# A change to a kernel

A Trainium2 kernel in raw Bass. Each change is traced through the code before it is run; then its result is given, and at the end why.

## The inputs

From the reference program:

~~~python
D_MODEL = 1024
BATCH = 1
SEQ = 1024
DEPTH = 1
DEC_BATCH = 8
DEC_SEQ = 8
PAST_LEN = 8192
PAGE_SIZE = 128
EPS = 1e-6
CONV_W = 4
LRU_WIDTH = D_MODEL
LRU_BLOCKS = 16
LRU_BLOCK = LRU_WIDTH // LRU_BLOCKS
LRU_C = 8.0
GLA_HEADS = 4
GLA_DK = D_MODEL // (2 * GLA_HEADS)
GLA_DV = D_MODEL // GLA_HEADS
GLA_RANK = 16
GLA_TAU = 16.0
GLA_CHUNK = 64
SSD_HEADS = 16
SSD_HEADDIM = D_MODEL // SSD_HEADS
SSD_WIDTH = SSD_HEADS * SSD_HEADDIM
SSD_GROUPS = 2
SSD_STATE = 64
SSD_CHUNK = 64
SSD_CONV_CH = SSD_WIDTH + 2 * SSD_GROUPS * SSD_STATE
MEM_TOKENS = 256
XA_HEADS = 4
XA_HD = D_MODEL // XA_HEADS
D_FF = 256 * (-(-(8 * D_MODEL) // (3 * 256)))
N_BRANCH = 3
IN_SIZES = (LRU_WIDTH, LRU_WIDTH,
            GLA_HEADS * GLA_DK, GLA_HEADS * GLA_DK, GLA_HEADS * GLA_DV, GLA_HEADS * GLA_DV, GLA_RANK,
            SSD_WIDTH, SSD_CONV_CH, SSD_HEADS,
            N_BRANCH * D_MODEL)
N_IN = sum(IN_SIZES)
kernel_name = 'hybrid_lru_gla_ssd_decoder_step'
~~~

The reference program's inputs, by name, type and shape:

~~~text
x_prompt: float32 [1, 1024, 1024]
x_sample: float32 [8, 8, 1024]
mem_prompt: float32 [1, 256, 1024]
state_lru_h: float32 [1, 8, 1024]
state_lru_conv: float32 [1, 8, 3, 1024]
state_gla_S: float32 [1, 8, 4, 128, 256]
state_ssd_h: float32 [1, 8, 16, 64, 64]
state_ssd_conv: float32 [1, 8, 3, 1280]
cache_mem_k: float32 [1, 8, 256, 4, 256]
cache_mem_v: float32 [1, 8, 256, 4, 256]
norm_mix: float32 [1, 1024]
w_in: float32 [1, 1024, 10528]
lru_conv_w: float32 [1, 4, 1024]
lru_conv_b: float32 [1, 1024]
lru_wa: float32 [1, 16, 64, 64]
lru_ba: float32 [1, 1024]
lru_wx: float32 [1, 16, 64, 64]
lru_bx: float32 [1, 1024]
lru_lambda: float32 [1, 1024]
w_lru_out: float32 [1, 1024, 1024]
gla_w_alpha: float32 [1, 16, 512]
gla_b_alpha: float32 [1, 512]
gla_norm: float32 [1, 256]
w_gla_out: float32 [1, 1024, 1024]
ssd_conv_w: float32 [1, 4, 1280]
ssd_conv_b: float32 [1, 1280]
ssd_dt_bias: float32 [1, 16]
ssd_a_log: float32 [1, 16]
ssd_d: float32 [1, 16]
ssd_norm: float32 [1, 1024]
w_ssd_out: float32 [1, 1024, 1024]
w_mix_out: float32 [1, 1024, 1024]
norm_xattn: float32 [1, 1024]
norm_mem: float32 [1, 1024]
w_xq: float32 [1, 1024, 1024]
w_xk: float32 [1, 1024, 1024]
w_xv: float32 [1, 1024, 1024]
w_xo: float32 [1, 1024, 1024]
norm_ffn: float32 [1, 1024]
w_ffn_gate: float32 [1, 1024, 2816]
w_ffn_up: float32 [1, 1024, 2816]
w_ffn_down: float32 [1, 2816, 1024]
norm_final: float32 [1024]
~~~

## The kernel

This version passes the check below. Parts that the changes do not touch are left out, as marked.

~~~python
from contextlib import ExitStack
import concourse.bass as bass
from concourse import mybir
F32 = mybir.dt.float32
F32R = mybir.dt.float32r
ALU = mybir.AluOpType
ACT = mybir.ActivationFunctionType
AX_X = mybir.AxisListType.X
P = 128
D = 1024
DT = D // P
LP = 1024
NB = 8
LS = 8
TS = NB * LS
T = LP + TS
TT = LP // P
GROUPS = [(0, 384), (384, 384), (768, 320)]
# ... lines 19 to 25 left out
M = 256
XH, XD = 4, 256
PAIRS = NB // 2
MEM_JOBS = [(kind, t) for kind in ("mk", "mv") for t in range(DT)]
MEM_BEHIND = [f"ob2_{t}" for t in range(2, DT - 1)] + [f"mx{t}" for t in range(DT)] + [f"xq{t}" for t in range(1, 4)]
MEM_JOB = dict(zip(MEM_BEHIND, MEM_JOBS))
FF = 2816
FT = FF // P
FC = FT // 2
# ... lines 35 to 40 stand in the diff
R_NMIX, R_NX, R_NFFN, R_NFIN, R_NMEM, R_NSSD, R_GLA, NROW = 40, 41, 42, 43, 44, 45, 46, 47
Q_CONV, Q_CW, Q_CB, QROW = 0, 24, 28, 29
def gap_parts(b, tiles, gaps):
    parts, steps = {}, 3 * DT
    todo = [(t, g) for t in tiles for g in range(len(GROUPS))]
    at = 0
    for gap, n in gaps:
        parts[gap] = []
        while n:
            m = min(n, steps - at)
            parts[gap].append((f"og{b}_{todo[0][0]}", *todo[0], at, at + m))
            at, n = at + m, n - m
            if at == steps:
                at = 0
# ... lines 55 to 78 left out
def plan():
# ... lines 80 to 85 left out
        for name, t, g, first, end in GAPS[key]:
# ... lines 87 to 92 left out
    def use(tiles, *names, n=len(GROUPS)):
        for name in names:
            banks(name, n)
        if len(tiles) == 2 and len(w) % SLOTS == SLOTS - 1:
            tiles = tiles[::-1]
        w.extend((*tile, f"{names[-1]}:{n - 1}") for tile in tiles)
# ... lines 99 to 190 left out
    for c in range(TT):
# ... lines 192 to 200 left out
        if 1 <= c <= PAIRS:
            banks(f"so{c - 1}", 1)
# ... lines 203 to 216 stand in the diff
            jobs.append(f"fd{FC - 1}_{t}:{g}")
# ... lines 218 to 222 left out
WLIST, JOBS = plan()
RING = 6
JOB, _uses, _turn = {}, [0] * RING, 0
for _name in JOBS:
    _bank = OWN_BANK.get(_name, _turn)
    if _name not in OWN_BANK:
        _turn = (_turn + 1) % RING
    JOB[_name] = (_bank, _uses[_bank])
    _uses[_bank] += 1
# ... lines 232 to 237 stand in the diff
    I, O = ins, outs
    ctx = ExitStack()
    with ctx:
        def sb(name, shape, dt=F32):
            return ctx.enter_context(nc.sbuf_tensor(name, shape, dt))
        def sem(name):
            return ctx.enter_context(nc.semaphore(name))
# ... lines 245 to 251 stand in the diff
        Hh = at("Hh", [P, DT, T], F32R, 0)
        Hl = at("Hl", [P, DT, T], F32R, HALF)
        Yh = at("Yh", [P, DT, T], F32R, 2 * HALF)
# ... lines 255 to 260 stand in the diff
        MNl = at("MNl", [P, DT, M], F32R, 4 * HALF - 4 * DT * M)
        MAh = at("MAh", [P, DT, M], F32R, 4 * (DT - 2) * T)
        MAl = at("MAl", [P, DT, M], F32R, HALF + 4 * (DT - 2) * T)
        Q = at("Q", [P, DT, T], F32, 3 * HALF)
        Fh = at("Fh", [P, 2, 2, T], F32R, 3 * HALF)
        Fl = at("Fl", [P, 2, 2, T], F32R, 3 * HALF + 16 * T)
        Wh = at("Wh", [P, SLOTS, DT, P], F32R, 4 * HALF + 4 * SLOTS * DT * P)
        Wr = at("Wr", [P, SLOTS, DT, P], F32, 4 * HALF)
        Wl = at("Wl", [P, SLOTS, DT, P], F32R, 4 * HALF)
        WK = sb("WK", [P, 8 * WT])
# ... lines 271 to 279 left out
        YT = sb("YT", [P, T // 2])
        rmask = YT[:].bitcast(mybir.dt.bfloat16)
        PV = sb("PV", [P, DT, NROW])
# ... lines 283 to 288 left out
        NSC = sb("NSC", [P, DT])
# ... lines 290 to 292 left out
        def wk(i, n=WT, off=0):
            return WK[:, i * WT + off:i * WT + off + n]
        PS = ctx.enter_context(nc.psum_tensor("PS", [P, RING, 512], F32))
# ... lines 296 to 341 left out
        KVh = at("KVh", [P, DT, T], F32, 0)
        KVl = at("KVl", [P, DT, T], F32, HALF)
# ... lines 344 to 353 left out
        for _which, _b, _i, _ in KV_LOADS:
            _loads[_i] += 1
            KV_AT[_which, _b] = (_i, 32 * _loads[_i])
        def KV(i):
            col = M * (1 + i // 2)
# ... lines 359 to 366 left out
            return wk(c % 2, D).rearrange("p (k t) -> p k t", k=DT)
# ... lines 368 to 377 stand in the diff
            return wk(1)[:, 0:T] if t % 2 == 0 else YA[:, min(t + 2, DT - 1)]
# ... lines 379 to 390 left out
        ps_ready = [sem(f"ps_ready{i}") for i in range(RING)]
        ps_free = [sem(f"ps_free{i}") for i in range(RING)]
        w_loaded = [sem(f"w_loaded{i}") for i in range(SLOTS)]
        w_split = sem("w_split")
        w_hi = sem("w_hi")
# ... lines 396 to 400 left out
        stored = sem("stored")
        pack_cols = sem("pack_cols")
# ... lines 403 to 408 stand in the diff
        def read(eng, name):
            i, n = JOB[name]
            eng.wait_ge(ps_free[i], n + 1)
        def free_bank(eng, name):
            i, n = JOB[name]
            if n:
                eng.wait_ge(ps_free[i], n)
        def branch_done(eng, b):
            if b == 0:
                eng.wait_ge(S("y_lo"), DT)
            elif b == 1:
                eng.wait_ge(S("gy_lo"), GH)
# ... lines 421 to 426 left out
        def gate_stored(eng, b, t):
# ... lines 428 to 430 left out
            for i in range(2):
                eng.wait_ge(S(f"m_put{i}"), 16 * (GATE_PUTS[2] + (3 * t + 4 - i) // 2))
        def gla_state_in(eng, h, b):
            eng.wait_ge(S(f"sb_in{b % 4}"), 16 * (h * 2 + b // 4 + 1))
        def bank(name):
            return PS[:, JOB[name][0]]
        def done(ins, name):
            ins.then_inc(ps_ready[JOB[name][0]], 1)
        def freed(ins, name):
            ins.then_inc(ps_free[JOB[name][0]], 1)
        n_stores = [0]
        sems = {}
        def S(name):
# ... lines 444 to 449 stand in the diff
            return ap.unsqueeze(2).broadcast_to([ap.shape[0], ap.shape[1], n])
# ... lines 451 to 454 left out
        def _(sp):
            src = {"in": "w_in", "lru_out": "w_lru_out", "gla_out": "w_gla_out", "ssd_out": "w_ssd_out",
                   "mix": "w_mix_out", "xk": "w_xk", "xv": "w_xv", "xq": "w_xq", "xo": "w_xo",
                   "fg": "w_ffn_gate", "fu": "w_ffn_up"}
            def first_vectors():
                sp.wait_ge(packs_zero, 2)
                for row, name, n in ((R_CW, "lru_conv_w", CW), (R_CB, "lru_conv_b", 1), (R_BA, "lru_ba", 1),
# ... lines 462 to 464 left out
                    src = I[name][0] if n > 1 else I[name]
# ... lines 466 to 481 left out
                for c in range(3, TT + 1):
                    sp.wait_ge(S("x_scaled"), c - 2)
                    sp.dma_start(XS(c)[0:P if c < TT else TS], x_rows(c)).then_inc(S(f"x_in{c % 3}"), 16)
            def load_caches():
                ready(sp, f"xq{DT - 1}:2")
                for which, b, i, free in KV_LOADS:
                    if free:
                        ready(sp, free)
# ... lines 490 to 499 stand in the diff
                    ready(sp, f"sw{PAIRS - 1}:0")
                if kind == "fd":
                    c, half = col
                    tile = I["w_ffn_down"][0, 2 * c * P:(2 * c + 2) * P, half * 512:half * 512 + 512]
                    dst = Wr[:, n % SLOTS].rearrange("p (k a) m -> p k (a m)", k=2)
                    sp.dma_start(dst, tile.rearrange("(k p) m -> p k m", p=P)).then_inc(w_loaded[n % SLOTS], 16)
                elif kind == "lowdt":
                    for i, start in enumerate((C_LOW, C_DT)):
                        tile = I["w_in"][0, :, start:start + 64]
                        ins = sp.dma_start(Wr[:, n % SLOTS, :, 64 * i:64 * i + 64], tile.rearrange("(k p) m -> p k m", p=P))
                        ins.then_inc(w_loaded[n % SLOTS] if i else S("dt_in"), 16)
# ... lines 511 to 516 stand in the diff
                read(sp, f"yt{c}:1")
                sp.dma_start(y, Out(c)).then_inc(S("out"), 16)
            sp.wait_ge(S("out"), 16 * (TT + 1))
        @block.gpsimd
        def _(pool):
            chain = [0]
            def link(ins):
                chain[0] += 1
                ins.then_inc(masks, 1)
                pool.wait_ge(masks, chain[0])
# ... lines 527 to 553 left out
            splits = [0]
            def split_to(end):
                for n in range(splits[0], min(end, NW)):
# ... lines 557 to 564 stand in the diff
            split_to(FIRST_W["in", C_Z + 7 * P] + 1 + SLOTS)
            def weight_x(q, part=None):
                c, g = divmod(q, 2)
# ... lines 568 to 598 left out
            split_to(w0 + DT)
            pool.wait_ge(S("wx2"), 2)
            weight_x(q, "skip")
# ... lines 602 to 607 stand in the diff
            def project_group(name, w, g, Rh, Rl, last=True):
                t0, n = GROUPS[g]
# ... lines 610 to 617 left out
            def fill(gap):
                for name, t, g, first, end in GAPS[gap]:
# ... lines 620 to 624 left out
                    for s in range(first, end):
                        L, R = ((Wh, Hh), (Wh, Hl), (Wl, Hh))[s % 3]
# ... lines 627 to 630 left out
            def project(name, w, Rh, Rl):
                pe.wait_ge(w_split, w + 1)
                for g in range(len(GROUPS)):
                    project_group(name, w, g, Rh, Rl)
            def project_by_tile(names, w, by_tile, between={}):
                pe.wait_ge(w_split, w + 2)
                for name in names:
                    for g in range(len(GROUPS)):
                        free_bank(pe, f"{name}:{g}")
                for k in range(DT):
                    if k in between:
                        between[k]()
                    pe.wait_ge(S(by_tile[0]), by_tile[1] + k + 1)
                    for j, name in enumerate(names):
                        for i, (L, R) in enumerate(((Wh, Hh), (Wh, Hl), (Wl, Hh))):
                            for g, (t0, n) in enumerate(GROUPS):
                                mm = pe.matmul(bank(f"{name}:{g}")[:, 0:n], L[:, (w + j) % SLOTS, k, :],
                                               R[:, k, t0:t0 + n], start=(k == 0 and i == 0),
                                               stop=(k == DT - 1 and i == 2))
                                if k == DT - 1 and i == 2:
                                    done(mm, f"{name}:{g}")
# ... lines 652 to 680 left out
            def turn(out, in_, n):
                return pe.transpose(out, in_, ident[0:n, 0:n])
# ... lines 683 to 774 left out
            for h in range(GH):
                A = [YA[:, i] for i in (2 * h, 2 * h + 1, DT + 2 * h, DT + 2 * h + 1)]
# ... lines 777 to 1064 left out
                if t in (1, 3):
                    turn_kv(f"kt{t // 2}", KT_m[:, 2 * t - 2:2 * t + 2], f"mk{2 * t + 1}")
# ... lines 1067 to 1073 stand in the diff
                        .then_inc(S("nrm_mm"), 1)
            project_by_tile(("xq0", "xq1"), FIRST_W["xq", 0], ("nrm_lo", 0),
                            {3: lambda: sum_norm(0, (0, 1)), 5: lambda: sum_norm(0, (2,))})
# ... lines 1077 to 1168 left out
            for c in range(TT):
# ... lines 1170 to 1184 left out
                if 1 <= c <= PAIRS:
                    turn_sample_out(c - 1)
# ... lines 1187 to 1200 stand in the diff
                        mm = pe.matmul(bank(f"{name}:{g}")[:, 0:n], lhsT, R[:, e % 2, k, t0:t0 + n],
                                       start=(k == 0 and i == 0), stop=(k == 1 and i == 2))
                done(mm, f"{name}:{g}")
            def turn_result(c):
                n = P if c < TT else TS
                name = f"yt{c}"
                read(pe, f"fd{FC - 1}_{DT - 1}:{c // 3}")
# ... lines 1208 to 1229 stand in the diff
                    if (g, t) in LAST:
# ... lines 1231 to 1234 left out
        def _(act):
            chain = [0]
            def link(ins):
                chain[0] += 1
                ins.then_inc(act_chain, 1)
                act.wait_ge(act_chain, chain[0])
# ... lines 1241 to 1455 left out
            for h in range(GH):
                A = [YA[:, i] for i in (2 * h, 2 * h + 1, DT + 2 * h, DT + 2 * h + 1)]
# ... lines 1458 to 1762 left out
            def square(i, k):
                if k >= 3:
                    act.wait_ge(S("nrm_sum"), NSUM * i + k - 2)
                if k < DT - 1:
                    act.activation(wk(4 + k % 2)[:, 0:T] if k else SQ[i], X[:, k], ACT.Square).then_inc(S("nrm_sq"), 1)
                    return
                for t0, n in GROUPS:
                    act.activation(wk(4 + k % 2)[:, t0:t0 + n], X[:, k, t0:t0 + n], ACT.Square).then_inc(S("nrm_sq"), 1)
            def roots(i):
                for part, (t0, n) in enumerate(SUM_GROUPS):
                    act.wait_ge(S("nrm_mm"), 3 * i + part + 1)
                    act.activation(SQ[i][:, t0:t0 + n], PM[:, part % 2, 0:n], ACT.Sqrt, bias=EPSC[:], scale=1.0 / D)\
                        .then_inc(S("nrm_std"), 1)
            def hi_scaled(k, row):
                act.activation(Hh[:, k], X[:, k], ACT.Copy, scale=PV[:, k, row:row + 1]).then_inc(S("nrm_hi"), 1)
# ... lines 1778 to 1851 left out
            def sample_probs(j):
# ... lines 1853 to 1855 left out
                for i in range(2):
                    col = 4 * (j % 2) + i
# ... lines 1858 to 1877 left out
            for c in range(TT):
# ... lines 1879 to 1888 left out
                if c < PAIRS:
# ... lines 1890 to 1920 stand in the diff
                ready(act, f"yt{c}:1")
# ... lines 1922 to 1924 left out
                act.activation(st, st, ACT.Sqrt, bias=EPSC[0:n], scale=1.0 / D).then_inc(S("nrm_std"), 1)
            act.wait_ge(stored, 16 * n_stores[0])
        @block.vector
        def _(dve):
            chain = [0]
            def link(ins):
                chain[0] += 1
                ins.then_inc(dve_chain, 1)
                dve.wait_ge(dve_chain, chain[0])
            def stt(out, in0, scalar, in1, op0, op1):
                return dve.scalar_tensor_tensor(out=out, in0=in0, scalar=scalar, in1=in1, op0=op0, op1=op1)
            MUL, ADD, SUB = ALU.mult, ALU.add, ALU.subtract
            def lo_sum(t):
                dve.wait_ge(S("mi_hi"), t + 1)
                dve.tensor_tensor(Hl[:, t], wk(4 + t % 2)[:, 0:T], Hh[:, t].bitcast(F32), SUB).then_inc(S("mi_lo"), 1)
# ... lines 1940 to 2050 left out
            A, TZ, TI, GP, U = (wk(i)[:, 0:T] for i in (2, 3, 4, 6, 7))
# ... lines 2052 to 2096 left out
            for h in range(GH):
                A = [YA[:, i] for i in (2 * h, 2 * h + 1, DT + 2 * h, DT + 2 * h + 1)]
# ... lines 2099 to 2391 left out
            def add_square(i, k):
                if k >= 2:
                    dve.wait_ge(S("nrm_sum"), NSUM * i + k - 1)
                if k < DT - 1:
                    dve.wait_ge(S("nrm_sq"), NSQ * i + k + 1)
                    dve.tensor_tensor(SQ[i], SQ[i], wk(4 + k % 2)[:, 0:T], ADD).then_inc(S("nrm_sum"), 1)
                    return
                for g, (t0, n) in enumerate(GROUPS):
# ... lines 2400 to 2409 stand in the diff
            for k in range(1, DT):
                add_square(0, k)
# ... lines 2412 to 2430 left out
                dve.tensor_scalar(mx, mx, -(XD ** -0.5), None, MUL).then_inc(S("x_max"), 1)
# ... lines 2432 to 2438 left out
                dve.tensor_tensor(p, p, bc(sums, M), MUL).then_inc(S("x_p"), 1)
# ... lines 2440 to 2459 left out
                dve.tensor_scalar(mx, mx, -(XD ** -0.5), None, MUL).then_inc(S("sp_max"), 1)
# ... lines 2461 to 2465 left out
                dve.tensor_tensor(p, p, bc(sums, M), MUL).then_inc(S("sp_p"), 1)
# ... lines 2467 to 2472 left out
            def sample_outputs(j):
                name = f"sw{j}:0"
                dve.wait_ge(S("so_hi"), j + 1)
                for i in range(2):
                    b = 2 * j + i
                    hi, lo = (A[:, :, LP + LS * b:LP + LS * b + LS].rearrange("p (h k) t -> p h k t", h=XH)
# ... lines 2479 to 2485 left out
            for c in range(TT):
# ... lines 2487 to 2497 left out
                if c < PAIRS:
                    sample_maxima(c)
# ... lines 2500 to 2542 stand in the diff
                st = ST[0:n, c:c + 1]
                link(dve.reciprocal(st, st))
# ... lines 2545 to 2550 left out
            for g, (t0, n) in enumerate(GROUPS):
# ... lines 2552 to 2558 stand in the diff
                    if (g, t) in LAST:
# ... lines 2560 to 2582 left out
    ins = {name: nc.dram_tensor(f"in_{name}", arrays[f"in_{name}"].shape, F32, kind="ExternalInput").ap()
           for name in _INS}
# ... lines 2585 to 2588 left out
~~~

## The check

Each version is built for the chip and then run in the instruction-level simulator with its race detector on. The run must end, and the outputs must be finite and agree with the reference within bounds. A version can fail by a data race, a semaphore race, a deadlock, NaN or inf, wrong values, a read of memory that it has not written, or a refusal by the build. The simulator fills memory that was never written with NaN and refuses most reads of bytes that still belong to an earlier tile. The race detector takes semaphore waits and drains, with what follows from them, as order. Queue order serves between TensorE's matmuls and transposes, except in the row-tile case below; on another engine it does not order a compute instruction's write after an earlier compute instruction's read, whatever the distance. It also counts as data races, when nothing orders them, two engines on one PSUM bank and 32-partition quadrant, reads included; two matmuls from different row tiles of one tiling mode into one bank and quadrant; and two Pool instructions in which different Q7 cores both read or both write the same 16 partitions, the cores being counted from each operand's start partition. A wait on an engine's compute instruction covers its earlier compute instructions. Most reads of SBUF or PSUM bytes last written under another tensor's name are refused, padding included.

## Change 1, to the kernel above

~~~diff
--- before.py
+++ after.py
@@ -35,6 +35,13 @@
 WT = 1152
 SLOTS = 3
 GELU_C = 0.7978845608028654
+TH = T // 2
+KH = DT // 2
+UNITS = 2 * FC
+PRODUCTS = ("A11", "A12", "S2", "S1", "S4", "S3", "A22")
+NP = len(PRODUCTS)
+WSLOTS = 6
+XO_ORDER = [t for k in range(KH) for t in (k, k + KH)]
 C_LX, C_LG, C_Q, C_K, C_V, C_R, C_LOW = 0, 1024, 2048, 2560, 3072, 4096, 5120
 C_Z, C_XBC, C_DT, C_GATE = 5136, 6160, 7440, 7456
 R_CONV, R_H0, R_CW, R_CB, R_BA, R_BX, R_LAM = 0, 24, 32, 36, 37, 38, 39
@@ -203,14 +210,14 @@
         banks(f"xv{c}", 2)
         if 1 <= c <= PAIRS:
             banks(f"sw{c - 1}", 1)
-    for t in range(DT):
+    for t in XO_ORDER:
         use([("xo", t * P)], f"xo{t}")
-    for c in range(FC + 1):
-        for i in range(2 if c < FC else 0):
-            use([("fg", (2 * c + i) * P)], f"fg{c}_{i}")
-            use([("fu", (2 * c + i) * P)], f"fu{c}_{i}")
-        for i in range(2 if 0 < c < FC else 0):
-            use([("fd", (c - 1, i))], *(f"fd{c - 1}_{t}" for t in range(4 * i, 4 * i + 4)))
+    for u in range(UNITS):
+        for i in range(2):
+            w.append((("fg", "fu")[u % 2], (u // 2 + FC * i) * P, 2 * u + i + 1))
+    for c in range(FC - 1):
+        for i in range(2):
+            use([("fd", (c, i))], *(f"fd{c}_{t}" for t in range(4 * i, 4 * i + 4)))
     w.extend((("fd", (FC - 1, i), f"fd{FC - 1}_{4 * i + 3}:2") for i in range(2)))
     for g in range(len(GROUPS)):
         for t in range(DT):
@@ -232,6 +239,7 @@
 STEP = {name: n + 1 for n, name in enumerate(("eps", "sc", "nb", "dt_raw", "dt_done", "h_zero", "dab", "cz"))}
 STEP |= {name: n + 1 for n, name in enumerate(("lam_exp", "dt_exp", "yi", "mem_std"))}
 FIRST_W = {}
+W_UNITS = len(WLIST) - 2 * UNITS - 2 * FC
 for _n, _tile in enumerate(WLIST):
     FIRST_W.setdefault(_tile[:2], _n)
 def build(nc, ins, outs):
@@ -245,7 +253,8 @@
         base = -(-nc.sbuf_base // 32) * 32
         NPQ = -(-CT * QROW // 8) * 8
         NSMALL = NPQ + 39 * DT + 27 * CT
-        arena = sb("arena", [P, (4 * DT * T) + 2 * SLOTS * DT * P + NSMALL + 8])
+        ARENA = 4 * (-(-((4 * DT * T) + 2 * SLOTS * DT * P + NSMALL + 8) // 8) * 8)
+        arena = sb("arena", [P, ARENA // 4])
         def at(name, shape, dt, offset):
             return nc.alloc_sbuf_tensor_at(name, shape, dt, offset=base + offset)
         HALF = 4 * DT * T
@@ -255,6 +264,14 @@
         Yl = at("Yl", [P, DT, T], F32R, 3 * HALF)
         YA = at("YA", [P, 2 * DT, T], F32, 2 * HALF)
         X = at("X", [P, DT, T], F32, 2 * HALF)
+        B11h, B11l, B21h, B21l = (at(f"b_{i}", [P, KH, TH], F32R, 3 * HALF + i * HALF // 4) for i in range(4))
+        T2h, T2l, T3h, T3l = (at(f"t_{i}", [P, KH, TH], F32R, i * HALF // 4) for i in range(4))
+        T1h, T1l, B22h, B22l = (at(f"u_{i}", [P, KH, TH], F32R, HALF + i * HALF // 4) for i in range(4))
+        T4h, T4l = (at(f"v_{i}", [P, KH, TH], F32R, 2 * HALF + i * HALF // 4) for i in range(2))
+        OPERAND = dict(zip(PRODUCTS, ((B11h, B11l), (B21h, B21l), (T2h, T2l), (T1h, T1l), (B22h, B22l), (T3h, T3l),
+                                      (T4h, T4l))))
+        X2 = at("X2", [P, DT, T], F32, HALF)
+        Wf = at("Wf", [P, 3, 2, KH, P], F32R, ARENA)
         XT = at("XT", [P, 2, TT + 1, P], F32, 3 * HALF)
         KM = at("KM", [P, 2, D], F32, 3 * HALF + 8 * (TT + 1) * P)
         MNh = at("MNh", [P, DT, M], F32R, 4 * HALF - 8 * DT * M)
@@ -368,10 +385,38 @@
         SQ = [wk(i)[:, 0:T] for i in (1, 6)]
         GAIN_OUT = wk(7, D)
         def Out(c):
-            return (KVh[:, c] if c < TT else KVl[:, 0])[0:P if c < TT else TS, 0:D]
+            return (KVh[:, c] if c < TT else X[:, 2])[0:P if c < TT else TS, 0:D]
         def turned(c):
             b = JOB[f"yt{c}:0"][0]
             return PS[0:P if c < TT else TS, b:b + 2, :]
+        def square_of(p):
+            return SQ[1] if p == 0 else WK[:, 4096 + (p + 1) % 2 * T:4096 + (p + 1) % 2 * T + T]
+        def T2r(k):
+            return (WK[:, 6272:6272 + TH], WK[:, 8000:8000 + TH], WK[:, 8000 + TH:8000 + T], YT[:])[k]
+        FTH = WK[:, 8000:8000 + T]
+        S1r, S2r = WK[:, 3072:3584], WK[:, 3584:4096]
+        def result(u):
+            if u % 2:
+                return X[:, KH:KH + 2]
+            return X[:, KH + 2:KH + 4] if u // 2 % 2 else WK[:, 4096:4096 + 2 * T].rearrange("p (n t) -> p n t", n=2)
+        def quarter(u, n, h):
+            return result(u)[:, n, h * TH:(h + 1) * TH].rearrange("p (c t) -> p c t", c=2)
+        def pair(m):
+            return PS[:, 2 * (m % 3):2 * (m % 3) + 2, 0:TH // 2]
+        def factor(m):
+            s = m % WSLOTS
+            if s < 3:
+                return (Wf[:, s, i] for i in range(2))
+            return (Wh[:, (W_UNITS + s) % SLOTS, KH * i:KH * i + KH] for i in range(2))
+        def raw(u, i):
+            return Wr[:, (W_UNITS + 2 * u + i) % SLOTS]
+        def weights_in(eng, u, i):
+            n = W_UNITS + 2 * u + i
+            eng.wait_ge(w_loaded[n % SLOTS], 16 * (n // SLOTS + 1))
+        def staged(c):
+            return (X[:, KH + 2:KH + 4], X[:, 0:2])[c % 2]
+        x_mid = nc.dram_tensor("x_mid", (DT, P, T), F32, kind="Internal").ap()
+        f_scr = nc.dram_tensor("f_scr", (FT, P, T), F32, kind="Internal").ap()
         NSUM, NSQ = DT + 1, DT + 2
         SUM_GROUPS = [(0, 512), (512, 512), (1024, 64)]
         def XC(t):
@@ -403,6 +448,9 @@
         NMASK = 25
         NPACK = 17
         NW = len(WLIST)
+        BANK_LAST = [[name for name in JOBS if name[:2] == "xo" and JOB[name][0] == b][-1] for b in range(RING)]
+        def out_number(m):
+            return (NP - 1) * (m // NP) + m % NP
         def ready(eng, name):
             i, n = JOB[name]
             eng.wait_ge(ps_ready[i], n + 1)
@@ -444,6 +492,22 @@
             if name not in sems:
                 sems[name] = sem(name)
             return sems[name]
+        LATE = {"op_hi": ("nrm_hi", DT),
+                "op_lo": ("nrm_lo", DT),
+                "op_raw": ("x_max", TT),
+                "y_sc": ("sp_max", PAIRS),
+                "s_add": ("x_p", TT),
+                "wc": ("sp_e", PAIRS),
+                "raw_free": ("sp_p", PAIRS),
+                "wp_done": ("kb_s", NB),
+                "p1_copy": ("so_hi", PAIRS),
+                "wp_out": ("mi_lo", DT),
+                "f_z": ("mi_hi", DT),
+                "f_b": ("xo_hi", 2 * TT)}
+        def S_late(name):
+            return S(LATE[name][0])
+        def wait_late(eng, name, n):
+            eng.wait_ge(S_late(name), LATE[name][1] + n)
         def seqs(ap):
             return ap[:, LP:T].rearrange("p (b l) -> p b l", b=NB)
         def bc(ap, n):
@@ -490,10 +554,14 @@
                     for m in range(2):
                         sp.dma_start(KV(i)[:, XH * m:XH * m + XH], I[f"cache_mem_{which}"][0, b, m * P:(m + 1) * P])\
                             .then_inc(S(f"kv_in{i}"), 16)
+            def load_features(c):
+                sp.dma_start(staged(c), f_scr[2 * c:2 * c + 2].rearrange("n p t -> p n t")).then_inc(S(f"f_in{c % 2}"), 16)
             for n, (kind, col, _) in enumerate(WLIST):
                 if n == SLOTS:
                     first_vectors()
-                if n >= SLOTS:
+                if n >= SLOTS and W_UNITS <= n - SLOTS < W_UNITS + 2 * UNITS:
+                    wait_late(sp, "raw_free", WLIST[n - SLOTS][2])
+                elif n >= SLOTS:
                     ready(sp, WLIST[n - SLOTS][2])
                 if kind == "xo" and col == 0:
                     load_caches()
@@ -511,6 +579,27 @@
                 else:
                     tile = I[src[kind]][0, :, col:col + P]
                     sp.dma_start(Wr[:, n % SLOTS], tile.rearrange("(k p) m -> p k m", p=P)).then_inc(w_loaded[n % SLOTS], 16)
+                if kind == "fd" and col == (0, 0):
+                    for i in range(2):
+                        sp.wait_ge(S(f"f_put{i}"), 16 * (FC - 1))
+                    load_features(0)
+                elif kind == "fd" and col == (1, 0):
+                    wait_late(sp, "wp_done", NP * (UNITS - 1) + 5)
+                    for i in range(2):
+                        sp.wait_ge(S(f"x_put{i}"), 16 * KH)
+                    for t in range(DT):
+                        if t >= 2:
+                            sp.wait_ge(S(f"x_back{t % 2}"), 16 * (t // 2))
+                        sp.dma_start(X2[:, t], x_mid[t]).then_inc(S(f"x_back{t % 2}"), 16)
+                    wait_late(sp, "wp_done", NP * UNITS)
+                    load_features(1)
+                elif kind == "fd" and col[1] == 1 and col[0] < FC - 2:
+                    c = col[0] + 2
+                    if 2 * c + 1 >= FC - 1:
+                        for i in range(2):
+                            sp.wait_ge(S(f"f_put{i}"), 16 * FC)
+                    sp.wait_ge(S("f_lo"), 2 * c - 2)
+                    load_features(c)
             for c in range(TT + 1):
                 y = O["y_prompt"][0, c * P:(c + 1) * P] if c < TT else O["y_sample"].rearrange("b l f -> (b l) f")
                 read(sp, f"yt{c}:0")
@@ -557,8 +646,11 @@
                     pool.wait_ge(w_loaded[n % SLOTS], 16 * (n // SLOTS + 1))
                     if WLIST[n][0] == "lowdt":
                         pool.wait_ge(S("dt_in"), 16)
+                    if WLIST[n][0] == "fd" and WLIST[n][1][0] < 2:
+                        last = max(m for m in range(NP * UNITS) if m % WSLOTS >= 3 and (W_UNITS + m % WSLOTS - n) % SLOTS == 0)
+                        wait_late(pool, "wp_done", last + 1)
                     pool.tensor_copy(Wh[:, n % SLOTS], Wr[:, n % SLOTS]).then_inc(w_hi, 1)
-                    pool.wait_ge(w_hi, n + 1)
+                    pool.wait_ge(w_hi, n + 1 + (NP * UNITS - 2 * UNITS if WLIST[n][0] == "fd" else 0))
                     pool.tensor_tensor(Wl[:, n % SLOTS], Wr[:, n % SLOTS], Wh[:, n % SLOTS].bitcast(F32),
                                        ALU.subtract).then_inc(w_split, 1)
                 splits[0] = max(splits[0], end)
@@ -602,6 +694,31 @@
             pool.wait_ge(S("si_mm"), NB)
             read(pool, f"ub{NB - 1}")
             weight_x(q + 1, "skip")
+            split_to(W_UNITS)
+            pool.wait_ge(S("nrm_sq"), NSQ + 1)
+            for m in range(NP * UNITS):
+                u, i = divmod(m, NP)
+                first, second = raw(u, 0), raw(u, 1)
+                of = {"A11": first[:, 0:KH], "A12": first[:, KH:DT], "A22": second[:, KH:DT], "S3": second[:, 0:KH],
+                      "S4": first[:, KH:DT], "S1": S1r.rearrange("p (k m) -> p k m", k=KH),
+                      "S2": S2r.rearrange("p (k m) -> p k m", k=KH)}[PRODUCTS[i]]
+                if PRODUCTS[i][0] == "S":
+                    wait_late(pool, "s_add", 4 * u + int(PRODUCTS[i][1]))
+                else:
+                    weights_in(pool, u, 1 if PRODUCTS[i] == "A22" else 0)
+                if m >= WSLOTS:
+                    wait_late(pool, "wp_done", m - WSLOTS + 1)
+                elif m >= 3:
+                    ready(pool, f"xo{XO_ORDER[DT - SLOTS + m - 3]}:2")
+                hi, lo = factor(m)
+                pool.tensor_copy(hi, of).then_inc(w_hi, 1)
+                pool.wait_ge(w_hi, W_UNITS + m + 1)
+                ins = pool.tensor_tensor(lo, of, hi.bitcast(F32), ALU.subtract)
+                ins.then_inc(S_late("wc"), 1)
+                if PRODUCTS[i] in ("S4", "A22"):
+                    wait_late(pool, "wc", m + 1)
+                    pool.sem_inc(S_late("raw_free"), 1)
+            splits[0] += 2 * UNITS
             split_to(NW)
         @block.tensor
         def _(pe):
@@ -1067,7 +1184,7 @@
             def sum_norm(i, parts):
                 for part in parts:
                     t0, n = SUM_GROUPS[part]
-                    pe.wait_ge(S("nrm_sum"), NSUM * (i + 1))
+                    pe.wait_ge(S("nrm_sum"), NSUM + (DT - 1 if i else 0))
                     if part == 2:
                         pe.wait_ge(S("nrm_std"), 3 * i + 1)
                     pe.matmul(PM[:, part % 2, 0:n], ones[:], SQ[i][:, t0:t0 + n], start=True, stop=True)\
@@ -1187,14 +1304,37 @@
             for a in range(2):
                 read(pe, f"xv{TT - 1}:{a}")
             read(pe, f"sw{PAIRS - 1}:0")
-            for t in range(DT):
+            for t in XO_ORDER:
                 project(f"xo{t}", FIRST_W["xo", t * P], Hh, Hl)
+            def product(m):
+                u, i = divmod(m, NP)
+                wait_late(pe, "wc", m + 1)
+                if m < 3:
+                    for name in BANK_LAST[2 * m:2 * m + 2]:
+                        read(pe, name)
+                elif (m - 3) % NP == 0:
+                    wait_late(pe, "p1_copy", (m - 3) // NP + 1)
+                else:
+                    wait_late(pe, "wp_out", out_number(m - 3))
+                Lh, Ll = factor(m)
+                Rh, Rl = OPERAND[PRODUCTS[i]]
+                for k in range(KH):
+                    if u == 0:
+                        wait_late(pe, "op_lo", 2 * k + i + 1 if i < 2 else KH * i + k + 1)
+                    for j, (L, R) in enumerate(((Lh, Rh), (Lh, Rl), (Ll, Rh))):
+                        for c in range(2):
+                            mm = pe.matmul(pair(m)[:, c], L[:, k, :], R[:, k, c * TH // 2:(c + 1) * TH // 2],
+                                           start=(k == 0 and j == 0), stop=(k == KH - 1 and j == 2))
+                mm.then_inc(S_late("wp_done"), 1)
             def down(e, t, g):
                 name = f"fd{e}_{t}"
                 w = FIRST_W["fd", (e, t // 4)]
                 t0, n = GROUPS[g]
-                pe.wait_ge(w_split, w + 1)
+                pe.wait_ge(w_split, w + 1 - 2 * UNITS)
                 free_bank(pe, f"{name}:{g}")
+                if e == 0 and t < 2:
+                    m = max(m for m in range(NP * UNITS - 3, NP * UNITS) if m % 3 == JOB[f"{name}:{g}"][0] // 2)
+                    wait_late(pe, "wp_out", out_number(m))
                 for k in range(2):
                     for i, (L, R) in enumerate(((Wh, Fh), (Wh, Fl), (Wl, Fh))):
                         lhsT = L[:, w % SLOTS].rearrange("p (k a) m -> p k (a m)", k=2)[:, k, t % 4 * P:(t % 4 + 1) * P]
@@ -1208,22 +1348,20 @@
                 for k in range(DT):
                     if k % 4 == 0:
                         free_bank(pe, f"{name}:{k // 4}")
-                    mm = turn(bank(f"{name}:{k // 4}")[0:n, k % 4 * P:(k % 4 + 1) * P], X[:, k, c * P:c * P + n], P)
+                    mm = turn(bank(f"{name}:{k // 4}")[0:n, k % 4 * P:(k % 4 + 1) * P], X2[:, k, c * P:c * P + n], P)
                     if k % 4 == 3:
                         done(mm, f"{name}:{k // 4}")
-            for c in range(FC + 1):
-                if c < FC:
-                    if c == 0:
-                        project_by_tile(("fg0_0", "fu0_0"), FIRST_W["fg", 0], ("nrm_lo", DT),
-                                        {3: lambda: sum_norm(1, (0, 1)), 5: lambda: sum_norm(1, (2,))})
-                    for i in range(1 if c == 0 else 0, 2):
-                        for kind in ("fg", "fu"):
-                            project(f"{kind}{c}_{i}", FIRST_W[kind, (2 * c + i) * P], Hh, Hl)
-                if c:
-                    pe.wait_ge(S("f_lo"), 2 * c)
-                    for t in range(DT if c < FC else 0):
-                        for g in range(len(GROUPS)):
-                            down(c - 1, t, g)
+            for m in range(NP * UNITS):
+                product(m)
+                if m == NP:
+                    sum_norm(1, (0, 1))
+                elif m == NP + 2:
+                    sum_norm(1, (2,))
+            for c in range(FC):
+                pe.wait_ge(S("f_lo"), 2 * c + 2)
+                for t in range(DT if c < FC - 1 else 0):
+                    for g in range(len(GROUPS)):
+                        down(c, t, g)
             for g in range(len(GROUPS)):
                 for t in range(DT):
                     down(FC - 1, t, g)
@@ -1890,31 +2028,89 @@
                     sample_probs(c)
                 if 1 <= c <= PAIRS:
                     sample_outputs(c - 1)
-            for t in range(DT):
+            def weight(t):
+                return PV[:, t, R_NFFN:R_NFFN + 1]
+            def factor_hi(name, k, src, scale=1.0):
+                act.activation(OPERAND[name][0][:, k], src, ACT.Copy, scale=scale).then_inc(S_late("op_hi"), 1)
+            act.wait_ge(stored, 16 * n_stores[0])
+            for p, t in enumerate(XO_ORDER):
                 for g in range(3):
                     read(act, f"xo{t}:{g}")
-                if t < DT - 1:
-                    square(1, t)
-            for k in range(DT):
-                hi_scaled(k, R_NFFN)
-                if k == 2:
-                    square(1, DT - 1)
+                act.dma_start(x_mid[t], X[:, t]).then_inc(S(f"x_put{p % 2}"), 16)
+                if p >= 3:
+                    act.wait_ge(S("nrm_sum"), NSUM + p - 2)
+                act.activation(square_of(p), X[:, t], ACT.Square).then_inc(S("nrm_sq"), 1)
+                if p % 2:
+                    k = t - KH
+                    act.wait_ge(S("x_put0"), 16 * (k + 1))
+                    act.wait_ge(S("nrm_sq"), NSQ + p)
+                    act.activation(X[:, k], X[:, k], ACT.Copy, scale=weight(k)).then_inc(S_late("y_sc"), 1)
+                    wait_late(act, "y_sc", k + 1)
+                    factor_hi("A11", k, X[:, k, 0:TH])
+                    factor_hi("A12", k, X[:, t, 0:TH], weight(t))
+            def first_result(u):
+                wait_late(act, "wp_done", NP * u + 1)
+                j = u // 2
+                if u % 2:
+                    act.wait_ge(S("f_h"), 2 * j)
+                    wait_late(act, "op_lo", NP * KH)
+                elif j >= 2:
+                    for i in range(2):
+                        act.wait_ge(S(f"f_put{i}"), 16 * (j - 1))
+                elif j == 0:
+                    act.wait_ge(S("nrm_sum"), NSUM + DT - 2)
+                act.activation(quarter(u, 1, 0), pair(NP * u), ACT.Copy).then_inc(S_late("p1_copy"), 1)
+            def tanh_gate(j, i):
+                wait_late(act, "f_z", 2 * j + i + 1)
+                if j or i:
+                    wait_late(act, "f_b", 2 * j + i)
+                elif j == 0:
+                    wait_late(act, "op_lo", 3 * KH)
+                act.activation(FTH, result(2 * j)[:, i], ACT.Tanh, scale=0.5).then_inc(S("f_th"), 1)
+            def store_features(j):
+                for i in range(2):
+                    act.wait_ge(S("f_h"), 2 * j + i + 1)
+                    act.dma_start(f_scr[j + FC * i], result(2 * j)[:, i]).then_inc(S(f"f_put{i}"), 16)
+            def features_hi(c):
+                act.wait_ge(S(f"f_in{c % 2}"), 16 * (c // 2 + 1))
+                if c >= 2:
+                    ready(act, f"fd{c - 2}_{DT - 1}:2")
+                else:
+                    wait_late(act, "wp_done", NP * (UNITS - 1) + 2)
+                for i in range(2):
+                    act.activation(Fh[:, c % 2, i], staged(c)[:, i], ACT.Copy).then_inc(S("f_hi"), 1)
+            for k in range(KH):
+                wait_late(act, "op_raw", 4 * k + 2)
+                factor_hi("S2", k, T2r(k))
+            for k in range(KH):
+                factor_hi("S1", k, X[:, k, 0:TH])
+            first_result(0)
+            for k in range(KH):
+                factor_hi("S4", k, X[:, KH + k, TH:T], weight(KH + k))
+            wait_late(act, "op_raw", 4 * KH)
+            for k in range(KH):
+                factor_hi("S3", k, X[:, k, TH:T])
+            wait_late(act, "op_lo", (NP - 1) * KH)
+            for k in range(KH):
+                factor_hi("A22", k, X[:, KH + k, 0:TH])
+            for u in range(1, UNITS):
+                first_result(u)
+                if u == 1:
+                    roots(1)
+                elif u % 2 == 0:
+                    tanh_gate(u // 2 - 1, 0)
+                    tanh_gate(u // 2 - 1, 1)
+                else:
+                    store_features((u - 3) // 2)
+            features_hi(0)
+            tanh_gate(FC - 1, 0)
+            features_hi(1)
+            tanh_gate(FC - 1, 1)
+            store_features(FC - 1)
             act.wait_ge(stored, 16 * n_stores[0])
             act.dma_start(GAIN_OUT, I["norm_final"].unsqueeze(0).broadcast_to([P, D])).then_inc(S("gain_in"), 16)
-            roots(1)
-            for c in range(FC):
-                for i in range(2):
-                    q = 2 * c + i
-                    name = f"fg{c}_{i}"
-                    if q >= 4:
-                        act.wait_ge(S("f_lo"), q - 3)
-                    for g in range(len(GROUPS)):
-                        read(act, f"{name}:{g}")
-                    act.activation(wk(q % 4)[:, 0:T], wk(4 + q % 2)[:, 0:T], ACT.Tanh, scale=0.5).then_inc(S("f_th"), 1)
-                    act.wait_ge(S("f_h"), q + 1)
-                    if q >= 4:
-                        ready(act, f"fd{c - 2}_{DT - 1}:2")
-                    act.activation(Fh[:, c % 2, i], wk(q % 4)[:, 0:T], ACT.Copy).then_inc(S("f_hi"), 1)
+            for c in range(2, FC):
+                features_hi(c)
             for c in range(TT + 1):
                 n = P if c < TT else TS
                 ready(act, f"yt{c}:0")
@@ -2400,10 +2596,13 @@
                     dve.wait_ge(S("nrm_sq"), NSQ * i + k + g + 1)
                     dve.tensor_tensor(SQ[i][:, t0:t0 + n], SQ[i][:, t0:t0 + n], wk(4 + k % 2)[:, t0:t0 + n], ADD)\
                         .then_inc(S("nrm_sum"), 1)
+            def inverse(i, part):
+                t0, n = SUM_GROUPS[part]
+                dve.wait_ge(S("nrm_std"), 3 * i + part + 1)
+                link(dve.reciprocal(SQ[i][:, t0:t0 + n], SQ[i][:, t0:t0 + n]))
             def inverses(i):
-                for part, (t0, n) in enumerate(SUM_GROUPS):
-                    dve.wait_ge(S("nrm_std"), 3 * i + part + 1)
-                    link(dve.reciprocal(SQ[i][:, t0:t0 + n], SQ[i][:, t0:t0 + n]))
+                for part in range(len(SUM_GROUPS)):
+                    inverse(i, part)
             def lo_scaled(i, k, row):
                 dve.wait_ge(S("nrm_hi"), DT * i + k + 1)
                 stt(Hl[:, k], X[:, k], PV[:, k, row:row + 1], Hh[:, k].bitcast(F32), MUL, SUB).then_inc(S("nrm_lo"), 1)
@@ -2500,43 +2699,168 @@
                     sample_probs(c)
                 if 1 <= c <= PAIRS:
                     sample_outputs(c - 1)
-            def add_to_x(name, t):
+            def add_to_x(name, t, X=X):
                 for g, (t0, n) in enumerate(GROUPS):
                     ready(dve, f"{name}:{g}")
                     freed(dve.tensor_tensor(X[:, t, t0:t0 + n], X[:, t, t0:t0 + n], bank(f"{name}:{g}")[:, 0:n], ADD),
                           f"{name}:{g}")
-            for t in range(DT):
+            def weight(t):
+                return PV[:, t, R_NFFN:R_NFFN + 1]
+            def add_square_of(p):
+                dve.wait_ge(S("nrm_sq"), NSQ + p + 1)
+                if p >= 2:
+                    dve.wait_ge(S("nrm_sum"), NSUM + p - 1)
+                dve.tensor_tensor(SQ[1], SQ[1], square_of(p), ADD).then_inc(S("nrm_sum"), 1)
+            n_lo = [0]
+            def factor_lo(name, k, src, scale=None):
+                n_lo[0] += 1
+                hi, lo = OPERAND[name]
+                wait_late(dve, "op_hi", n_lo[0])
+                if scale is None:
+                    ins = dve.tensor_tensor(lo[:, k], src, hi[:, k].bitcast(F32), SUB)
+                else:
+                    ins = stt(lo[:, k], src, scale, hi[:, k].bitcast(F32), MUL, SUB)
+                ins.then_inc(S_late("op_lo"), 1)
+            def inputs_lo(k):
+                wait_late(dve, "y_sc", k + 1)
+                factor_lo("A11", k, X[:, k, 0:TH])
+                factor_lo("A12", k, X[:, KH + k, 0:TH], weight(KH + k))
+            n_raw = [0]
+            def made(ins):
+                n_raw[0] += 1
+                ins.then_inc(S_late("op_raw"), 1)
+                wait_late(dve, "op_raw", n_raw[0])
+            def first_sums(k):
+                wait_late(dve, "op_lo", 2 * k + 2)
+                made(dve.tensor_tensor(X[:, k, 0:TH], X[:, k, TH:T], X[:, k, 0:TH], SUB))
+                made(stt(T2r(k), X[:, KH + k, TH:T], weight(KH + k), X[:, k, 0:TH], MUL, SUB))
+            def second_sums(k):
+                dve.wait_ge(S("x_put1"), 16 * (k + 1))
+                made(stt(X[:, k, TH:T], X[:, KH + k, TH:T], weight(KH + k), X[:, k, TH:T], MUL, SUB))
+                made(stt(X[:, KH + k, 0:TH], X[:, KH + k, 0:TH], weight(KH + k), T2r(k), MUL, SUB))
+            n_add = [0]
+            def weight_sums(u, *which):
+                def summed(ins):
+                    n_add[0] += 1
+                    ins.then_inc(S_late("s_add"), 1)
+                    wait_late(dve, "s_add", n_add[0])
+                def flat(ap):
+                    return ap.rearrange("p k m -> p (k m)")
+                first, second = raw(u, 0), raw(u, 1)
+                for s in which:
+                    if s == 1:
+                        weights_in(dve, u, 0)
+                        weights_in(dve, u, 1)
+                        if u:
+                            wait_late(dve, "wc", NP * (u - 1) + 4)
+                        summed(dve.tensor_tensor(S1r, flat(second[:, 0:KH]), flat(second[:, KH:DT]), ADD))
+                    elif s == 2:
+                        summed(dve.tensor_tensor(S2r, S1r, flat(first[:, 0:KH]), SUB))
+                    elif s == 3:
+                        summed(dve.tensor_tensor(flat(second[:, 0:KH]), flat(first[:, 0:KH]), flat(second[:, 0:KH]), SUB))
+                    else:
+                        wait_late(dve, "wc", NP * u + 2)
+                        summed(dve.tensor_tensor(flat(first[:, KH:DT]), flat(first[:, KH:DT]), S2r, SUB))
+            def take(u, i):
+                m = NP * u + i
+                C11, C12, C21, C22 = (quarter(u, n, h) for n in range(2) for h in range(2))
+                wait_late(dve, "wp_done", m + 1)
+                if i == 1:
+                    wait_late(dve, "p1_copy", u + 1)
+                else:
+                    wait_late(dve, "wp_out", out_number(m) - 1)
+                if PRODUCTS[i] == "A12":
+                    ins = dve.tensor_tensor(C11, C21, pair(m), ADD)
+                elif PRODUCTS[i] == "S2":
+                    ins = dve.tensor_tensor(C21, C21, pair(m), ADD)
+                elif PRODUCTS[i] == "S1":
+                    ins = dve.tensor_tensor(C22, C21, pair(m), ADD)
+                elif PRODUCTS[i] == "S4":
+                    ins = dve.tensor_tensor(C12, C22, pair(m), ADD)
+                elif PRODUCTS[i] == "S3":
+                    link(dve.tensor_tensor(C21, C21, pair(m), ADD))
+                    ins = dve.tensor_tensor(C22, C22, pair(m), ADD)
+                else:
+                    ins = dve.tensor_tensor(C21, C21, pair(m), ADD)
+                ins.then_inc(S_late("wp_out"), 1)
+            def feature_step(j, i, step):
+                z, up = result(2 * j)[:, i], result(2 * j + 1)[:, i]
+                q = 2 * j + i
+                if step == 0:
+                    wait_late(dve, "wp_out", (NP - 1) * (2 * j + 2))
+                    dve.tensor_tensor(z, z, SQ[1], MUL).then_inc(S_late("f_z"), 1)
+                elif step == 1:
+                    dve.wait_ge(S("f_th"), q + 1)
+                    stt(z, FTH, 1.0, z, ADD, MUL).then_inc(S_late("f_b"), 1)
+                elif step == 2:
+                    wait_late(dve, "f_b", q + 1)
+                    link(stt(z, z, 0.5, up, MUL, MUL))
+                else:
+                    dve.tensor_tensor(z, z, SQ[1], MUL).then_inc(S("f_h"), 1)
+            def features_lo(c):
+                for i in range(2):
+                    dve.wait_ge(S("f_hi"), 2 * c + i + 1)
+                    dve.tensor_tensor(Fl[:, c % 2, i], staged(c)[:, i], Fh[:, c % 2, i].bitcast(F32), SUB)\
+                        .then_inc(S("f_lo"), 1)
+            for p, t in enumerate(XO_ORDER):
+                if p == DT - 1:
+                    weight_sums(0, 1, 2, 3, 4)
                 add_to_x(f"xo{t}", t)
-                if t >= 2:
-                    add_square(1, t - 1)
-            for k in range(DT):
-                lo_scaled(1, k, R_NFFN)
-                if k == 2:
-                    add_square(1, DT - 1)
-            inverses(1)
-            for c in range(FC + 1):
-                for i in range(2 if c < FC else 0):
-                    q = 2 * c + i
-                    h = wk(q % 4)[:, 0:T]
-                    z = wk(4 + q % 2)[:, 0:T]
-                    for g, (t0, n) in enumerate(GROUPS):
-                        name = f"fg{c}_{i}:{g}"
-                        ready(dve, name)
-                        freed(dve.tensor_tensor(z[:, t0:t0 + n], bank(name)[:, 0:n], SQ[1][:, t0:t0 + n], MUL), name)
-                    dve.wait_ge(S("f_th"), q + 1)
-                    link(stt(h, h, 1.0, z, ADD, MUL))
-                    for g, (t0, n) in enumerate(GROUPS):
-                        name = f"fu{c}_{i}:{g}"
-                        ready(dve, name)
-                        freed(stt(h[:, t0:t0 + n], h[:, t0:t0 + n], 0.5, bank(name)[:, 0:n], MUL, MUL), name)
-                    for g in range(3):
-                        read(dve, f"fu{c}_{i}:{g}")
-                    dve.tensor_tensor(h, h, SQ[1], MUL).then_inc(S("f_h"), 1)
-                    dve.wait_ge(S("f_hi"), q + 1)
-                    dve.tensor_tensor(Fl[:, c % 2, i], h, Fh[:, c % 2, i].bitcast(F32), SUB).then_inc(S("f_lo"), 1)
-                if 0 < c < FC:
-                    for t in range(DT):
-                        add_to_x(f"fd{c - 1}_{t}", t)
+                if p >= 2:
+                    add_square_of(p - 1)
+                if p % 2 == 0 and p:
+                    k = t - 1
+                    inputs_lo(k)
+                    first_sums(k)
+                    second_sums(k)
+            inputs_lo(KH - 1)
+            first_sums(KH - 1)
+            for k in range(KH):
+                factor_lo("S2", k, T2r(k))
+            add_square_of(DT - 1)
+            dve.wait_ge(S("nrm_sum"), NSUM + DT - 1)
+            take(0, 1)
+            for k in range(KH):
+                factor_lo("S1", k, X[:, k, 0:TH])
+            take(0, 2)
+            second_sums(KH - 1)
+            for k in range(KH):
+                factor_lo("S4", k, X[:, KH + k, TH:T], weight(KH + k))
+            take(0, 3)
+            for k in range(KH):
+                factor_lo("S3", k, X[:, k, TH:T])
+            take(0, 4)
+            for k in range(KH):
+                factor_lo("A22", k, X[:, KH + k, 0:TH])
+            weight_sums(1, 1, 2)
+            take(0, 5)
+            weight_sums(1, 3, 4)
+            take(0, 6)
+            STEPS = {0: [(0, 0)], 1: [(1, 0)], 2: [(0, 1)], 3: [(0, 2)], 4: [(0, 3), (1, 1)], 5: [(1, 2)], 6: [(1, 3)]}
+            for u in range(1, UNITS):
+                for i in range(NP):
+                    if i:
+                        take(u, i)
+                    if u % 2 == 0:
+                        for step in STEPS[i]:
+                            feature_step(u // 2 - 1, *step)
+                    if u + 1 < UNITS:
+                        weight_sums(u + 1, *{1: (1, 2), 2: (3,), 4: (4,)}.get(i, ()))
+                    if u == 1 and i in (3, 4, 5):
+                        inverse(1, i - 3)
+                    if u == UNITS - 1 and i == 4:
+                        features_lo(0)
+            for c in range(FC - 1):
+                for t in range(DT):
+                    if c == 0:
+                        dve.wait_ge(S(f"x_back{t % 2}"), 16 * (t // 2 + 1))
+                    add_to_x(f"fd{c}_{t}", t, X2)
+                    if c == 0 and t % 2 == 0:
+                        feature_step(FC - 1, *((0, 0), (1, 0), (0, 1), (0, 2))[t // 2])
+                    if c == 1 and t % 2 == 0:
+                        feature_step(FC - 1, *((0, 3), (1, 1), (1, 2), (1, 3))[t // 2])
+                    if t == (DT - 2 if c == 0 else 3):
+                        features_lo(c + 1)
             def scale_result(c):
                 n = P if c < TT else TS
                 dve.wait_ge(S("nrm_std"), 6 + c + 1)
@@ -2552,7 +2876,7 @@
                 for t in range(DT):
                     name = f"fd{FC - 1}_{t}:{g}"
                     ready(dve, name)
-                    freed(dve.tensor_tensor(X[:, t, t0:t0 + n], X[:, t, t0:t0 + n], bank(name)[:, 0:n], ADD), name)
+                    freed(dve.tensor_tensor(X2[:, t, t0:t0 + n], X2[:, t, t0:t0 + n], bank(name)[:, 0:n], ADD), name)
                     if late is not None and (g, t - 1) in LAST:
                         scale_result(late)
                         late = None
~~~

### Trace

1. Hunks in order.
 - Constants: TH=544, KH=4, FC=11, UNITS=22, NP=7.
 - WLIST: 44 "fg"/"fu" tiles with integer release marks, `fd` c=0..9, then fd10. Gate and up jobs leave the PSUM ring.
 - `ARENA` rounded to 32 bytes. Operand buffers over Hh, Hl, X and the 3*HALF region; `X2` over Hl; `Wf` over the start of WK.
 - Helpers: `square_of`, `T2r`, `FTH`, `result`, `pair`, `factor`, `raw`, `staged`; DRAM `x_mid`, `f_scr`.
 - `LATE` reuses finished semaphores with offsets.
 - SP: new release waits, feature loads, X2 reload.
 - Pool: 154 factor splits, `raw_free`.
 - PE: 154 products, `sum_norm` between them, the new `down` waits, transposes from X2.
 - ACT: stores to x_mid, operand high parts, first results, tanh, feature stores, `features_hi`.
 - DVE: sums, low parts, weight sums, `take`, feature steps, `features_lo`, additions into X2.

2. Is the algebra right? S1=A21+A22, S2=S1−A11, S3=A11−A21, S4=A12−S2. T1=B12−B11, T2=B22−T1, T3=B22−B12, and the code's T4 is B21−T2. `take`: C11=P1+A12·B21; C21=P1+S2·T2; C22=C21+S1·T1; C12=C22+S4·B22; then S3·T3 goes into C21 and C22; C21 adds A22·T4, whose sign matches T4. The Winograd form is correct.

3. Do operand bytes collide? T4h and T4l (8704 bytes each) lie on X[0:4]. ACT writes T4h after `wait_late(act, "op_lo", (NP - 1) * KH)`, 24, by when the S1 and S3 low parts have read X[0:4]; DVE writes T4l behind ACT's high parts. `result(1)` in X[4:6] waits for op_lo 28. T2r(1) and T2r(2) lie under FTH, and op_lo 12 covers them. Square buffers at WK 4096 and 5184: `first_result(0)` writes 5184..5728 and waits nrm_sum +6, so p=6's square has been read; `take(0,1)` writes 4096 after +7. Clear.

4. Is X overwritten before its store? Scaling waits `x_put0` 16*(k+1); `second_sums(k)` waits `x_put1`. T1 overwrites X[k,0:TH] after op_lo 2k+2, and each low part waited for its high part. Closed.

5. Pool factors and raw slots. Factor m goes to Wf (m%6<3) or Wh; m≥6 waits wp_done m−5, the product that used the slot. m=3..5 wait for the xo tile in the same Wh slot. raw(u,0) is released after S4, by which time s_add 4u+4 covers DVE's reads; raw(u,1) after A22. For u=1, i=1, DVE needs the tiles of u=2, hence raw_free 3, hence Pool m=11, which needs s_add 8 (already made) and wp_done 6 (product 8 is already done). No cycle.

6. PSUM. `pair(m)` holds 272 columns in each of two banks. m<3 waits for the last xo frees in those banks; later m waits p1_copy if m−3 is a P1, else `out_number(m - 3)`. The first six fd jobs (t<2, three groups) wait for m=151..153. Ring counts of fd continue from xo because the units do not enter JOBS. Consistent.

7. Norm. Seven sums give NSUM+7, the count `sum_norm(1)` waits for. PE's part 2 follows product 9 and waits nrm_std 4, which ACT posts in `roots(1)` after `first_result(1)` (product 7). It proceeds.

8. Steady feature pipeline, u=4 (j=1): step 0 of i=0 posts f_z 3; ACT's tanh waits f_z 3 and f_b 2; DVE steps at i=1..6 follow. `store_features(1)` is at u=5, after f_h 4. Result reuse at u=6 (j=3, X[6:8]) waits f_put 16*2. Sound.

9. The fd counts: w_hi for tile n is n+1+110, since 154 factor copies replaced 44; w_split is w+1−44. Both agree with the increments.

10. The handover at the end. SP at fd(0,0) waits f_put 160, met by `store_features(9)` at u=21, then loads features 0. ACT runs `features_hi(0)` (f_hi 2), and DVE's `features_lo(0)` at u=21, i=4 follows. SP at fd(0,1) waits f_lo 2 and loads features 2; at fd(1,0) it reloads X2 and then loads features 1. ACT's program order from here is:
 `features_hi(0)`; `tanh_gate(FC - 1, 0)`; `features_hi(1)`; `tanh_gate(FC - 1, 1)`; `store_features(FC - 1)`; `stored`; gain; `for c in range(2, FC): features_hi(c)`.

11. DVE, c=0. t=0 posts f_z 21, t=2 posts f_z 22, t=4 takes f_th 21 and posts f_b 21, t=6 does (0,2) and then `features_lo(1)`, needing f_hi 3 and 4 from `features_hi(1)`. ACT has passed tanh 21 and can supply them. Then ACT's second tanh has f_z 22 and f_b 21, and posts f_th 22. So c=0 completes.

12. DVE, c=1. t=0 runs (0,3): f_h 21. t=2 runs (1,1): f_b 22. t=3: `if t == (DT - 2 if c == 0 else 3)` is true, so `features_lo(2)` runs, whose first line is `dve.wait_ge(S("f_hi"), 2 * c + i + 1)` with c=2, i=0: f_hi ≥ 5. Steps (1,2) and (1,3) are still to come, at t=4 and t=6.

13. Who posts f_hi 5? Only `features_hi(2)`, in ACT's final loop. Before it ACT is in `store_features(10)`: for i=0 it waits f_h 21, met; for i=1 it waits `2 * j + i + 1` = 22. f_h is incremented only in step 3: 20 times for j=0..9, 21 at t=0, and 22 at c=1, t=6, behind DVE's wait.

14. Could another increment break this? f_hi is posted only in `features_hi`: 0 gives 2, 1 gives 4. No printed line adds to f_h elsewhere. ACT cannot pass a wait in its own stream, nor DVE. So DVE waits for ACT's f_hi 5 and ACT waits for DVE's f_h 22, on every schedule. PE then also stalls, since f_lo 6 never comes and the banks of fd1 stay full.

15. Weighing. Steps 2 to 9 show no race or wrong value on the printed lines; the totals behind `LATE` (kb_s, xo_hi, sp_e) stand in lines left out. The circular wait of steps 12 and 13 is certain and depends on no timing. The expected outcome is a hang in the first fd rounds, after all the products have run.

Verdict before the run: it deadlocks (chance of passing: 4 in 100).

### Result

The version deadlocked.

~~~text
DeadlockException: Deadlock detected!
simulate(): machine quiescent with 35 timeline(s) still parked — deadlock:
  core 0 I-20395: parked on SemWait { wait: SyncWait { sync_type: semaphore, id: 110, ant_name: Some("ps_free4"), wait_mode: sem_ge_imm, wait_value: Some(146), wait_reg: None }, receive_overhead_ns: 29 }
  core 0 I-2335: parked on SemWait { wait: SyncWait { sync_type: semaphore, id: 114, ant_name: Some("w_loaded2"), wait_mode: sem_ge_imm, wait_value: Some(1056), wait_reg: None }, receive_overhead_ns: 35 }
[cut]
~~~

## Trying a fix

Steps 12 and 13 found it: `features_lo(2)` at `t == 3` precedes `f_h` 22. Message: `w_loaded2` at 1056 = 16·66 is tile 197, likely `fd` (3, 0), released only by `fd1_7:2`; `ps_free4` at 146 is likely PE lacking a bank in that round.

~~~diff
--- before.py
+++ after.py
@@ -2860,5 +2860,5 @@
                     if c == 1 and t % 2 == 0:
                         feature_step(FC - 1, *((0, 3), (1, 1), (1, 2), (1, 3))[t // 2])
-                    if t == (DT - 2 if c == 0 else 3):
+                    if t == (DT - 2 if c < 2 else 3):
                         features_lo(c + 1)
             def scale_result(c):
~~~

At c=1, t=6 DVE now issues `feature_step` (1, 3), giving `f_h` 22, before `features_lo(2)`; ACT can then store and post `f_hi` 5 and 6. SP waits `f_lo` 6 at `fd` (2, 1), with both `fd1` weight tiles already loaded, so no new cycle appears. No space or count changes. A race or wrong value in the tail, hidden by the hang, remains the main risk. Chance of passing: 86 in 100.

The patched version passed the check.

The printed lines of the message show only two of the 35 parked waits, and neither is the `f_hi` nor the `f_h` wait; those two follow from the code, and the pass confirms that VectorE's order at c=1 was the fault. The patched version was not run on a chip. The patch cures it and undoes nothing: `features_lo(2)` moves behind three more additions into `X2`. Running the four steps of c=1 at t=0 to 3 would be another way, not tried here. Which tile stands at 197 rests on left-out lines of `plan()`, as the try's "likely" allows.

## Why change 1 failed

The rule: a wait must not stand in front of the step whose increment the other engine needs before it can answer. It comes from the code's waits and the Trainium skill's PSUM page, by which the ScalarE and VectorE queues are strict FIFO. Before the change, each pass of both loops finished the feature product, then its high part, then its low part, so the order held by itself. A chip would hang too; that is not run.

The trace in hindsight. The trace's forecast was right. Steps 12 and 13 decided it, and step 14 closed the other sources.

Recounting gives the same 110 extra `w_hi` increments (154−44), `f_put` 160, products 151 to 153, and `raw_free` 3 at m=11.

Step 15 left the totals behind `LATE` open, because their lines are left out; the patched version keeps that table and passed, so in the simulator the doubt is settled. The trace named no second fault, and the run showed none.

To carry over. When a change spreads pipeline steps over two engines' in-order streams, write both streams side by side at the handover and check that each wait's increment does not stand behind the other engine's blocked wait; the last rounds, with their special placements, need their own count.
